# Reordering the mixer output projection, row transposes and router logits across the tensor, scalar and vector engines

A Trainium2 kernel in raw Bass, reviewed for correctness before it was run.

## The reference

~~~python
import jax, jax.numpy as jnp
from jax import lax
import numpy as np
D_MODEL = 1024
BATCH = 1
SEQ = 512
DEPTH = 2
GRID_W = 64
CTX_LEN = 256
N_MIXERS = 2
N_MLA_LAYERS = (DEPTH + 1) // 2
N_CONV_LAYERS = DEPTH // 2
MLA_HEADS = 8
QK_NOPE = 128
QK_ROPE = 64
QK_DIM = QK_NOPE + QK_ROPE
V_DIM = 128
Q_LORA = 384
KV_LORA = 256
ROPE_FREQS = QK_ROPE // 4
ROPE_THETA = 10000.0
ATTN_SCALE = QK_DIM ** -0.5
Q_BLOCK = 128
CONV_WIDTH = 3
N_EXPERTS = 16
EC_CAPACITY = 2
D_EXPERT = 1024
EPS = 1e-6
ADA_INIT = 0.5
kernel_name = "hybrid_mla_shortconv_ecmoe_dit"
def rmsnorm(x, g):
    xf = x.astype(jnp.float32)
    y = xf * lax.rsqrt(jnp.mean(xf * xf, axis=-1, keepdims=True) + EPS)
    return (y * g.astype(jnp.float32)).astype(x.dtype)
def modulate(x, g, shift, scale):
    return rmsnorm(x, g) * (1 + scale) + shift
def adaln(cond, w, b):
    m = jax.nn.silu(cond) @ w + b
    return jnp.split(m, 6, axis=-1)
def axial_rope_angles(n):
    rows = n // GRID_W
    row = jnp.broadcast_to(jnp.arange(rows, dtype=jnp.float32)[:, None], (rows, GRID_W)).reshape(-1)
    col = jnp.broadcast_to(jnp.arange(GRID_W, dtype=jnp.float32)[None, :], (rows, GRID_W)).reshape(-1)
    inv = ROPE_THETA ** (-jnp.arange(ROPE_FREQS, dtype=jnp.float32) / ROPE_FREQS)
    return jnp.stack([row, col], axis=-1)[:, :, None] * inv
def apply_axial_rope(x, ang):
    cos = jnp.cos(ang)[None, :, None].astype(x.dtype)
    sin = jnp.sin(ang)[None, :, None].astype(x.dtype)
    xr = x.reshape(x.shape[:-1] + (2, 2, ROPE_FREQS))
    x1, x2 = xr[..., 0, :], xr[..., 1, :]
    out = jnp.stack([x1 * cos - x2 * sin, x2 * cos + x1 * sin], axis=-2)
    return out.reshape(x.shape)
def mla_queries(q_lat, q_norm, w_qb, q_gain, ang):
    b, n, _ = q_lat.shape
    q = (rmsnorm(q_lat, q_norm) @ w_qb).reshape(b, n, MLA_HEADS, QK_DIM)
    q = rmsnorm(q, q_gain)
    if ang is not None:
        q = jnp.concatenate([q[..., :QK_NOPE], apply_axial_rope(q[..., QK_NOPE:], ang)], axis=-1)
    return q
def mla_keys_values(kv_lat, k_rope, kv_norm, w_kvb, k_gain, ang):
    b, n, _ = kv_lat.shape
    kv = (rmsnorm(kv_lat, kv_norm) @ w_kvb).reshape(b, n, MLA_HEADS, QK_NOPE + V_DIM)
    k_nope, v = kv[..., :QK_NOPE], kv[..., QK_NOPE:]
    k_pe = jnp.broadcast_to(k_rope[:, :, None, :], (b, n, MLA_HEADS, QK_ROPE))
    k = rmsnorm(jnp.concatenate([k_nope, k_pe], axis=-1), k_gain)
    if ang is not None:
        k = jnp.concatenate([k[..., :QK_NOPE], apply_axial_rope(k[..., QK_NOPE:], ang)], axis=-1)
    return k, v
def attend(q, k, v):
    s = jnp.einsum('bqhd,bkhd->bhqk', q, k, preferred_element_type=jnp.float32) * ATTN_SCALE
    p = jax.nn.softmax(s, axis=-1).astype(v.dtype)
    return jnp.einsum('bhqk,bkhv->bqhv', p, v)
def latent_attention(q, k, v):
    b, n, h, d = q.shape
    nb = n // Q_BLOCK
    qb = jnp.moveaxis(q.reshape(b, nb, Q_BLOCK, h, d), 1, 0)
    o = lax.map(lambda qi: attend(qi, k, v), qb)
    return jnp.moveaxis(o, 0, 1).reshape(b, n, h * V_DIM)
def short_conv_mixer(h, w_in, conv_w, w_out):
    b_gate, c_gate, val = jnp.split(h @ w_in, 3, axis=-1)
    u = c_gate * val
    y = lax.conv_general_dilated(
        u, conv_w[:, None, :].astype(u.dtype), window_strides=(1,),
        padding=((CONV_WIDTH // 2, CONV_WIDTH // 2),),
        dimension_numbers=('NWC', 'WIO', 'NWC'), feature_group_count=D_MODEL)
    return (b_gate * y) @ w_out
def ec_moe(h, w_router, w_gate, w_up, w_down):
    b, n, d = h.shape
    cap = EC_CAPACITY * n // N_EXPERTS
    logits = jnp.einsum('bnd,de->ben', h, w_router, preferred_element_type=jnp.float32)
    aff = jax.nn.softmax(logits, axis=1)
    g, idx = lax.top_k(aff, cap)
    xs = jax.vmap(lambda hb, ib: hb[ib])(h, idx)
    a = jnp.einsum('becd,edf->becf', xs, w_gate)
    u = jnp.einsum('becd,edf->becf', xs, w_up)
    y = jnp.einsum('becf,efd->becd', jax.nn.silu(a) * u, w_down) * g[..., None].astype(h.dtype)
    return jax.vmap(lambda yb, ib: jnp.zeros((n, d), yb.dtype).at[ib.reshape(-1)].add(yb.reshape(-1, d)))(y, idx)
def setup_inputs(seed: int = 0) -> dict:
    key = jax.random.key(seed)
    ks = jax.random.split(key, 24)
    def nrm(k, shape, scale):
        return jax.random.normal(k, shape, jnp.float32) * scale
    return {
        "x": nrm(ks[0], (BATCH, SEQ, D_MODEL), 1.0),
        "c": nrm(ks[1], (BATCH, D_MODEL), 1.0),
        "ctx": nrm(ks[2], (BATCH, CTX_LEN, D_MODEL), 1.0),
        "c_ctx": nrm(ks[3], (D_MODEL,), 1.0),
        "norm_mix": 1.0 + nrm(ks[4], (DEPTH, D_MODEL), 0.1),
        "norm_ffn": 1.0 + nrm(ks[5], (DEPTH, D_MODEL), 0.1),
        "ada_w": nrm(ks[6], (DEPTH, D_MODEL, 6 * D_MODEL), ADA_INIT * D_MODEL ** -0.5),
        "ada_b": nrm(ks[7], (DEPTH, 6 * D_MODEL), 0.01),
        "mla_w_in": nrm(ks[8], (N_MLA_LAYERS, D_MODEL, Q_LORA + KV_LORA + QK_ROPE), D_MODEL ** -0.5),
        "mla_q_norm": 1.0 + nrm(ks[9], (N_MLA_LAYERS, Q_LORA), 0.1),
        "mla_w_qb": nrm(ks[10], (N_MLA_LAYERS, Q_LORA, MLA_HEADS * QK_DIM), Q_LORA ** -0.5),
        "mla_kv_norm": 1.0 + nrm(ks[11], (N_MLA_LAYERS, KV_LORA), 0.1),
        "mla_w_kvb": nrm(ks[12], (N_MLA_LAYERS, KV_LORA, MLA_HEADS * (QK_NOPE + V_DIM)), KV_LORA ** -0.5),
        "mla_q_gain": 1.0 + nrm(ks[13], (N_MLA_LAYERS, QK_DIM), 0.1),
        "mla_k_gain": 1.0 + nrm(ks[14], (N_MLA_LAYERS, QK_DIM), 0.1),
        "mla_w_out": nrm(ks[15], (N_MLA_LAYERS, MLA_HEADS * V_DIM, D_MODEL), (MLA_HEADS * V_DIM) ** -0.5),
        "conv_w_in": nrm(ks[16], (N_CONV_LAYERS, D_MODEL, 3 * D_MODEL), D_MODEL ** -0.5),
        "conv_w": nrm(ks[17], (N_CONV_LAYERS, CONV_WIDTH, D_MODEL), CONV_WIDTH ** -0.5),
        "conv_w_out": nrm(ks[18], (N_CONV_LAYERS, D_MODEL, D_MODEL), D_MODEL ** -0.5),
        "router_w": nrm(ks[19], (DEPTH, D_MODEL, N_EXPERTS), D_MODEL ** -0.5),
        "exp_w_gate": nrm(ks[20], (DEPTH, N_EXPERTS, D_MODEL, D_EXPERT), D_MODEL ** -0.5),
        "exp_w_up": nrm(ks[21], (DEPTH, N_EXPERTS, D_MODEL, D_EXPERT), D_MODEL ** -0.5),
        "exp_w_down": nrm(ks[22], (DEPTH, N_EXPERTS, D_EXPERT, D_MODEL), D_EXPERT ** -0.5),
    }
def reference(x, c, ctx, c_ctx, norm_mix, norm_ffn, ada_w, ada_b,
              mla_w_in, mla_q_norm, mla_w_qb, mla_kv_norm, mla_w_kvb, mla_q_gain, mla_k_gain, mla_w_out,
              conv_w_in, conv_w, conv_w_out, router_w, exp_w_gate, exp_w_up, exp_w_down):
    b, n, _ = x.shape
    ang = axial_rope_angles(n)
    for i in range(DEPTH):
        m = i // N_MIXERS
        sh_m, sc_m, g_m, sh_f, sc_f, g_f = adaln(c[:, None, :], ada_w[i], ada_b[i])
        ctx_live = any(j % N_MIXERS == 0 for j in range(i + 1, DEPTH))
        ctx_read_here = (i % N_MIXERS == 0)
        if ctx_live or ctx_read_here:
            csh_m, csc_m, cg_m, csh_f, csc_f, cg_f = adaln(c_ctx[None, None, :], ada_w[i], ada_b[i])
            hc = modulate(ctx, norm_mix[i], csh_m, csc_m)
        hx = modulate(x, norm_mix[i], sh_m, sc_m)
        if i % N_MIXERS == 0:
            q_lat, kv_lat, k_rope = jnp.split(hx @ mla_w_in[m], [Q_LORA, Q_LORA + KV_LORA], axis=-1)
            qx = mla_queries(q_lat, mla_q_norm[m], mla_w_qb[m], mla_q_gain[m], ang)
            kx, vx = mla_keys_values(kv_lat, k_rope, mla_kv_norm[m], mla_w_kvb[m], mla_k_gain[m], ang)
            kv_lat_c, k_rope_c = jnp.split(hc @ mla_w_in[m][:, Q_LORA:], [KV_LORA], axis=-1)
            kc, vc = mla_keys_values(kv_lat_c, k_rope_c, mla_kv_norm[m], mla_w_kvb[m], mla_k_gain[m], None)
            ox = latent_attention(qx, jnp.concatenate([kc, kx], axis=1), jnp.concatenate([vc, vx], axis=1))
            x = x + g_m * (ox @ mla_w_out[m])
            if ctx_live:
                qc = mla_queries(hc @ mla_w_in[m][:, :Q_LORA], mla_q_norm[m], mla_w_qb[m], mla_q_gain[m], None)
                oc = attend(qc, kc, vc).reshape(b, ctx.shape[1], MLA_HEADS * V_DIM)
                ctx = ctx + cg_m * (oc @ mla_w_out[m])
        else:
            x = x + g_m * short_conv_mixer(hx, conv_w_in[m], conv_w[m], conv_w_out[m])
            if ctx_live:
                ctx = ctx + cg_m * short_conv_mixer(hc, conv_w_in[m], conv_w[m], conv_w_out[m])
        x = x + g_f * ec_moe(modulate(x, norm_ffn[i], sh_f, sc_f), router_w[i], exp_w_gate[i], exp_w_up[i], exp_w_down[i])
        if ctx_live:
            ctx = ctx + cg_f * ec_moe(modulate(ctx, norm_ffn[i], csh_f, csc_f), router_w[i], exp_w_gate[i], exp_w_up[i], exp_w_down[i])
    return x
_drawn_inputs = setup_inputs
def setup_inputs(seed=0):
    import zlib
    import numpy as np
    out = dict(_drawn_inputs(seed))
    spreads = {}
    factors = {'ctx': 4.267,
     'ada_b': 3.113,
     'mla_q_norm': 8.0,
     'mla_kv_norm': 5.673,
     'mla_q_gain': 8.0,
     'mla_k_gain': 8.0,
     'norm_ffn': 4.217}
    for name, (base, spread) in spreads.items():
        noise = np.random.default_rng([zlib.crc32(name.encode()), seed]).standard_normal(out[name].shape)
        drawn = base * np.exp(spread * noise) if base else spread * noise
        out[name] = __import__('jax').numpy.asarray(drawn.astype(out[name].dtype))
    for name, factor in factors.items():
        out[name] = (out[name] * factor).astype(out[name].dtype)
    return out
~~~

## The kernel before

This version passed the check below.

Parts that the change does not touch are left out, as marked.

~~~python
from contextlib import ExitStack
import numpy as np
import concourse.bass as bass
from concourse import mybir
F32 = mybir.dt.float32
U32 = mybir.dt.uint32
ALU = mybir.AluOpType
ACT = mybir.ActivationFunctionType
AX = mybir.AxisListType
P = 128
BANK = 512
GRID_W = 64
ROPE_THETA = 10000.0
EPS = 1e-6
EC_CAPACITY = 2
class Chain:
    def __init__(self, eng, sem):
        self.eng, self.sem, self.n = eng, sem, 0
    def link(self, ins):
        self.n = self.n + 1
        ins.then_inc(self.sem, 1)
        self.eng.wait_ge(self.sem, self.n)
# ... lines 23 to 31 left out
def build(nc, x, c, ctx, c_ctx, norm_mix, norm_ffn, ada_w, ada_b, mla_w_in, mla_q_norm, mla_w_qb,
          mla_kv_norm, mla_w_kvb, mla_q_gain, mla_k_gain, mla_w_out, conv_w_in, conv_w, conv_w_out,
          router_w, exp_w_gate, exp_w_up, exp_w_down, ident_in, rope_in, out):
    _, T, D = x.shape
    CX = ctx.shape[1]
    KEYS = CX + T
    KC = D // P
    XT, CT = T // P, CX // P
    NT = XT + CT
    QL, KVL = mla_q_norm.shape[1], mla_kv_norm.shape[1]
    QC, KVC = QL // P, KVL // P
    QK = mla_q_gain.shape[1]
    NOPE = P
    ROPE = QK - NOPE
    RF = ROPE // 4
    HEADS = mla_w_qb.shape[2] // QK
    PAIRS = HEADS // 2
    LAT = mla_w_in.shape[2]
    VD = mla_w_kvb.shape[2] // HEADS - NOPE
    E, FF = exp_w_gate.shape[1], exp_w_gate.shape[3]
    CAP = EC_CAPACITY * T // E
    SCALE = float(QK) ** -0.5
    HALF = D // 2
    SCR = KEYS // 2
    UNITS = 6 * D // BANK
    FIRST_UNITS = 4
    assert VD == P and D == FF == 2 * BANK and T == BANK and CAP * 2 == P and D == KC * P and LAT == QL + KVL + ROPE
    es = ExitStack()
    with es:
        def sb(name, cols, dt=F32, rows=P):
            return es.enter_context(nc.sbuf_tensor(name, [rows, cols], dt))[:, :]
        def sem(name):
            return es.enter_context(nc.semaphore(name))
        R = [sb(f"ring{n}", KC * FF) for n in range(3)]
        W = sb("work", 22528)
        PS = es.enter_context(nc.psum_tensor("ps", [P, 8, BANK], F32))
# ... lines 68 to 78 left out
        NR = 127
        V_NM, V_NF, V_ADA, V_QN, V_KVN, V_GQ, V_GK, V_CONV = 0, 16, 32, 96, 99, 101, 102, 103
# ... lines 81 to 108 left out
        xn_dram = nc.dram_tensor("xn_rows", (T, D), F32, kind="Internal").ap()
        mid_dram = nc.dram_tensor("mid_rows", (T, D), F32, kind="Internal").ap()
        parts_dram = [nc.dram_tensor(f"ada_parts{L}", (UNITS, P, BANK), F32, kind="Internal").ap() for L in range(2)]
# ... lines 112 to 204 left out
        TILES = [CT + t for t in range(XT)] + list(range(CT))
        PARTS = 4
        U0, U1 = (UNITS - FIRST_UNITS) // PAIRS, UNITS // PAIRS
        UP = U0 + U1
        T_BANKS = [0, 1, 3, 4, 5]
        ADA_BANKS = [2, 6]
        LAT_BANKS = [4, 2]
        PAIR_BANKS = [0, 2, 7, 7, 7]
        K_PARTS = [(0, 8), (8, 2 * NT)]
        PROJ_BANKS = [6, 7, 1, 3]
        BEHIND = {1: 2, 4: 3, 7: 4}
# ... lines 216 to 218 left out
        LATER = [(0, n) for n in range(FIRST_UNITS, UNITS)] + [(1, n) for n in range(UNITS)]
# ... lines 220 to 225 left out
        def _(sp):
# ... lines 227 to 234 left out
            for L in range(2):
                sp.dma_start(gate_mix[L], ada_b[L:L + 1, 2 * D:3 * D].to_broadcast([P, D])).then_inc(misc_in, 16)
                for h in range(2):
                    sp.dma_start(gate_ffn[L][64 * h:64 * h + 64, :],
                                  ada_b[L:L + 1, 5 * D + HALF * h:5 * D + HALF * (h + 1)].to_broadcast([64, HALF])
                                  ).then_inc(misc_in, 16)
                sp.dma_start(router[L], router_w[L].rearrange("(k p) e -> p k e", p=P)).then_inc(misc_in, 16)
            for h in range(2):
                sp.dma_start(rope_gain[:, h, :], (mla_q_gain, mla_k_gain)[h][:, NOPE:QK].to_broadcast([P, ROPE])).then_inc(misc_in, 16)
# ... lines 244 to 268 left out
            sp.wait_ge(unit_mm, UP * PAIRS)
            sp.dma_start(mla_out[1], mla_w_out[0, :, BANK:D].rearrange("(k p) n -> p k n", p=P)).then_inc(out_half_in, 16)
            sp.wait_ge(unit_stored[0], 16 * 3 * PAIRS)
            sp.wait_ge(unit_stored[1], 16 * 2 * PAIRS)
# ... lines 273 to 280 left out
            def stores(L):
                for t in range(XT):
# ... lines 283 to 285 left out
                    if L == 1 and t == XT - 1:
                        sp.wait_ge(mo_done[1], XT)
                        load_expert(exp_w_gate, wg1, 1, 1, wg1_in)
                    sp.wait_ge(x_new[L], t + 1)
                    sp.dma_start(acc_dram[L][t * P:(t + 1) * P, :], xres[L][:, t, :]).then_inc(acc_stored[L], 16)
                    sp.wait_ge(xn_ready[L], t + 1)
                    sp.dma_start(xn_dram[t * P:(t + 1) * P, :], xnt[:, t % 2, :]).then_inc((xn_st0, xn_st1)[t % 2][L], 16)
            def expert_stream(L):
                sp.wait_ge(xs_in0[L], 16)
# ... lines 295 to 310 left out
            sp.wait_ge(oT_ready, HEADS)
            sp.dma_start(xres[0], x[0].rearrange("(t p) d -> p t d", p=P)).then_inc(xres_in, 16)
            load_expert(exp_w_gate, wg, 0, 0, wg_in[0])
            sp.wait_ge(ada_sum, UNITS)
            load_parts(1, 0)
            stores(0)
            sp.wait_ge(mo_done[0], XT)
            load_expert(exp_w_up, wu, 0, 0, wu_in[0])
            load_expert(exp_w_down, wd, 0, 0, wd_in[0])
# ... lines 320 to 327 left out
            sp.wait_ge(scattered[0], 16 * E)
            sp.dma_start(xres[1], mid_dram.rearrange("(t p) d -> p t d", p=P)).then_inc(xres_in, 16)
            for h in range(2):
                load_conv(conv_w_in, w_cc, 1, h, cc_in[h])
# ... lines 332 to 342 left out
        def _(pe):
# ... lines 344 to 375 left out
            pe.wait_ge(silu_c, 1)
            tr(PS[:, 7, 0:2 * KC], cond_rows[0:2 * KC, :], ident[0:2 * KC, 0:2 * KC]).then_inc(setup_T, 1)
            def input_T(g):
                b = T_BANKS[g % 5]
# ... lines 380 to 391 left out
            pe.wait_ge(vec_in, 16 * 12)
            tr(PS[:, 7, P:P + NR], vec_rows[0:NR, :], ident[0:NR, 0:NR]).then_inc(setup_T, 1)
            pe.wait_ge(consts, 4)
            pe.wait_ge(setup_out, 2)
# ... lines 396 to 436 left out
            def pair(i):
# ... lines 438 to 473 left out
                for g, srcs in enumerate(groups):
# ... lines 475 to 487 left out
                    for q, src in enumerate(srcs):
                        last = tr(PS[:, 4 + g % 2, q * P:(q + 1) * P], src, ident)
                    last.then_inc(trn, 1)
                def scores(r):
# ... lines 492 to 499 left out
                    for h in range(2):
                        o = PS[:, 2 * (r % 2) + h, 0:SCR]
                        mm(o, qT[:, j, t * P:(t + 1) * P], kT[:, j, h * SCR:(h + 1) * SCR], start=True, stop=False)
                        last = mm(o, qTr[64 * j:64 * j + 64, t * P:(t + 1) * P],
                                  kTr[64 * j:64 * j + 64, h * SCR:(h + 1) * SCR], start=False, stop=True)
                    last.then_inc(s_done, 1)
                def probs_T(r):
# ... lines 507 to 509 left out
                    for q in range(NT):
                        last = tr(PS[:, 4 + q // 4, (q % 4) * P:(q % 4 + 1) * P], prob[:, r % 2, q * P:(q + 1) * P], ident)
                    last.then_inc(pT_done, 1)
                def values(j):
                    if j == 1:
                        pe.wait_ge(unit_copied, UP * i + UP)
                    pe.wait_ge(pT_a, 8 * i + 4 * j + 4)
                    pe.wait_ge(pT_d, 8 * i + 4 * j + 4)
                    for q in range(NT):
                        last = mm(PS[:, 6 + j, :], kvtok[:, q, 256 * j + NOPE:256 * j + NOPE + VD], pT[j][:, q, :],
                                  start=q == 0, stop=q == NT - 1)
                    last.then_inc(pv_done, 1)
                for r in range(2 * XT):
                    scores(r)
                    if r >= 1:
                        probs_T(r - 1)
                    if r in BEHIND:
                        unit(BEHIND[r])
                    if r == 5:
                        values(0)
                probs_T(2 * XT - 1)
                values(1)
            first_then_loop(pe, pair, PAIRS)
            def mixer_out(L):
                pe.wait_ge(mixw_in[L], 16)
                if L == 0:
                    pe.wait_ge(oT_ready, HEADS)
                else:
                    pe.wait_ge(z_ready, KC)
                for t in range(XT + 2):
                    if t < XT:
                        if t >= 2:
                            pe.wait_ge(x_std[L], t - 1)
                        for h in range(2):
                            if L == 0 and t == 0 and h == 1:
                                pe.wait_ge(out_half_in, 16)
                            for k in range(KC):
                                last = mm(PS[:, 2 * (t % 2) + h, :], mixT[L][:, k, t * P:(t + 1) * P],
                                          w_out[L][h][:, k, :], start=k == 0, stop=k == KC - 1)
                        last.then_inc(mo_done[L], 1)
                    if L == 0 and t < 2:
                        for g in later_units(t):
                            ada_collect(g)
                    if 1 <= t <= XT:
                        v = t - 1
                        pe.wait_ge(xn_ready[L], v + 1)
                        pe.wait_ge(hf_a[L], v)
                        pe.wait_ge(hf_d[L], v)
                        for k in range(KC):
                            last = tr(PS[:, 4 + k // 4, (k % 4) * P:(k % 4 + 1) * P], xnt[:, v % 2, k * P:(k + 1) * P], ident)
                        last.then_inc(xnT[L], 1)
                    if 2 <= t <= XT + 1:
                        v = t - 2
                        pe.wait_ge(hf_a[L], v + 1)
                        for k in range(KC):
                            if k == KC // 2:
                                pe.wait_ge(hf_d[L], v + 1)
                            last = mm(PS[:, 6, v * E:(v + 1) * E], hfT[:, v % 2, k * P:(k + 1) * P], router[L][:, k, :],
                                      start=k == 0, stop=k == KC - 1)
                        last.then_inc(lg_done[L], 1)
                pe.wait_ge(lg_aff[L], 1)
                for t in range(XT):
                    last = tr(PS[0:E, 7, t * P:(t + 1) * P], aff[:, t, :], ident)
                last.then_inc(affT_ps[L], 1)
                pe.wait_ge(slots_f[L], 1)
                tr(PS[:, 7, 0:E], slots_i, ident[0:E, 0:E])
                tr(PS[:, 7, E:2 * E], slots_v, ident[0:E, 0:E]).then_inc(slots_T[L], 1)
            def experts(L):
                def rows_T(i, s):
                    pe.wait_ge((xs_in0, xs_in1)[s][L], 16 * i + 16)
                    wait(pe, xs_mod[L], 2 * i + s)
                    for q in range(4):
                        last = tr(PS[:, 4, q * P:(q + 1) * P], xs[:, s, q * P:(q + 1) * P], ident)
                    last.then_inc(xs_T[L], 1)
                def halves(bank, lhsT, w, done):
                    for k in range(KC):
                        lhs = lhsT[:, (k % 4) * P + 64 * (k // 4):(k % 4) * P + 64 * (k // 4) + 64]
                        for h in range(2):
                            last = mm(PS[64 * h:64 * h + 64, bank, :], lhs, w[:, k, h * BANK:(h + 1) * BANK],
                                      start=k == 0, stop=k == KC - 1)
                    last.then_inc(done, 1)
                def ring_loads(e):
                    return 1 if isinstance(e, int) and e == 0 else e
                def two_experts(i):
                    for s in range(2):
                        e = 2 * i + s
                        pe.wait_ge(xs_mod[L], e + 1)
                        ahead = isinstance(e, int) and e == 1
                        if ahead:
                            pe.wait_ge(wg1_in, 16 * PARTS * (L + 1))
# ... lines 600 to 608 left out
                        halves(1, xsT[:, s, :], wu1 if ahead else wu, up_mm[L])
                        if not (isinstance(e, int) and e == E - 1):
                            rows_T(i + s, 1 - s)
                        pe.wait_ge(hid_ok[L], e + 1)
                        wait(pe, hidT_ok[L], e)
                        for q in range(4):
                            last = tr(PS[:, 3, q * P:(q + 1) * P], hid[:, q * P:(q + 1) * P], ident)
                        last.then_inc(hid_T[L], 1)
                        pe.wait_ge(wd_in[L], 16 * PARTS * (e + 1))
                        pe.wait_ge(hidT_ok[L], e + 1)
                        wait(pe, y_ok[L], e)
                        halves(2, hidT, wd, down_mm[L])
                rows_T(0, 0)
                first_then_loop(pe, two_experts, E // 2, last=1)
            mixer_out(0)
            experts(0)
            pe.wait_ge(xn_in, NT + XT)
            for g in range(KC):
                if g >= 4:
                    pe.wait_ge(inT_a, KC + g - 3)
                for t in range(XT):
                    last = tr(PS[:, g % 4, t * P:(t + 1) * P], xnc[:, t, g * P:(g + 1) * P], ident)
                last.then_inc(inT, 1)
            pe.wait_ge(inT_a, 2 * KC)
# ... lines 633 to 646 left out
        def _(act):
# ... lines 648 to 650 left out
            act.dma_start(cond_rows[KC:2 * KC, :], c_ctx.rearrange("(k p) -> k p", p=P)).then_inc(cond_in, 16)
            act.dma_start(ident, ident_in).then_inc(cond_in, 16)
            vecs = [(V_NM, norm_mix.rearrange("a (k p) -> (a k) p", p=P)), (V_NF, norm_ffn.rearrange("a (k p) -> (a k) p", p=P)),
                    (V_QN, mla_q_norm.rearrange("a (k p) -> (a k) p", p=P)), (V_KVN, mla_kv_norm.rearrange("a (k p) -> (a k) p", p=P)),
# ... lines 655 to 670 left out
            act.wait_ge(consts, 3)
            f(stat[:, 8:8 + NT], stat[:, 0:NT], ACT.Sqrt, bias=eps, scale=1.0 / D).then_inc(std_in, 1)
            def ada_copy(u):
                act.wait_ge(ada_main, u + 1)
# ... lines 675 to 677 left out
            for u in range(FIRST_UNITS):
                ada_copy(u)
            act.wait_ge(mod_ready, 1)
            for g in range(KC):
                act.wait_ge(inT, g + 1)
                f(hT[:, g, CX:KEYS], PS[:, T_BANKS[g % 5], :], ACT.Identity, bias=modv[0][0][:, 0, g, 0:1],
                  scale=scl[0][0][:, g, 0:1]).then_inc(inT_a, 1)
            for n, j in enumerate(TILES):
                act.wait_ge(lat_done, n + 1)
# ... lines 687 to 698 left out
                if j >= CT:
                    f(stat[:, 40 + j:41 + j], stat[:, 16 + j:17 + j], ACT.Sqrt, bias=eps, scale=1.0 / QL)
                f(stat[:, 48 + j:49 + j], stat[:, 24 + j:25 + j], ACT.Sqrt, bias=eps, scale=1.0 / KVL).then_inc(lat_std, 1)
            act.wait_ge(lat_n, NT)
            def pair(i):
# ... lines 704 to 714 left out
                act.wait_ge(proj_d, 5 * i + 2)
                f(sqq, qtok.rearrange("p t (h n) -> p (t h) n", h=2), ACT.Square).then_inc(sq_ready, 1)
                take(4)
                act.wait_ge(ss_ready, 3 * i + 1)
                f(smal[:, 40:48], smal[:, 32:40], ACT.Sqrt, bias=eps, scale=1.0 / QK).then_inc(std_ready, 1)
                copy_unit(0)
                take(6)
                def square_k(m):
# ... lines 723 to 725 left out
                    f(sqk[:, lo:hi, :], kvtok.rearrange("p t (h n) -> p (t h) n", h=2)[:, lo:hi, 0:NOPE],
                      ACT.Square).then_inc(sq_ready, 1)
                def root_k(m):
                    act.wait_ge(ss_ready, 3 * i + 2 + m)
                    lo, hi = K_PARTS[m]
                    f(smal[:, 16 + lo:16 + hi], smal[:, lo:hi], ACT.Sqrt, bias=eps, scale=1.0 / QK).then_inc(std_ready, 1)
                square_k(0)
                take(8)
# ... lines 734 to 737 left out
                for g in (0, 2, 4, 6):
                    act.wait_ge(trn, 8 * i + g + 1)
                    if g == 0:
                        ins = f(qT[:, 0, :], PS[:, 4, :], ACT.Copy, scale=gqk)
                    elif g == 2:
                        ins = f(qTr, PS[:, 4, :], ACT.Copy)
                    elif g == 4:
                        ins = f(kT[:, 1, 0:BANK], PS[:, 4, :], ACT.Copy)
                    else:
                        ins = f(kTr[:, 0:BANK], PS[:, 4, :], ACT.Copy)
                    ins.then_inc(trn_a, 1)
                def take_pT(r):
                    act.wait_ge(pT_done, 8 * i + r + 1)
                    f(pT[r // XT][:, 0:4, (r % XT) * P:(r % XT + 1) * P], PS[:, 4, :].rearrange("p (a b) -> p a b", a=4),
                      ACT.Copy).then_inc(pT_a, 1)
                def take_o(j):
                    act.wait_ge(pv_done, 2 * i + j + 1)
                    f(oT[:, bass.ds(2 * i + j, 1), :].rearrange("p a t -> p (a t)"), PS[:, 6 + j, :], ACT.Copy).then_inc(oT_ready, 1)
                for r in range(2 * XT):
                    if r == 6:
                        take_o(0)
                    if r >= 1:
                        take_pT(r - 1)
                    act.wait_ge(nmax, 8 * i + r + 1)
                    f(prob[:, r % 2, :].rearrange("p (a b) -> p a b", a=2), PS[:, 2 * (r % 2):2 * (r % 2) + 2, 0:SCR], ACT.Exp,
                      bias=stat[:, 64 + r % 2:65 + r % 2], scale=SCALE,
                      accum_out=stat[:, 68 + r % 2:69 + r % 2]).then_inc(exp_done, 1)
                    if r in BEHIND:
                        copy_unit(BEHIND[r])
                take_pT(2 * XT - 1)
                take_o(1)
            first_then_loop(act, pair, PAIRS)
            def router_part(L):
                for t in range(XT + 1):
                    if t < XT:
                        act.wait_ge(x_new[L], t + 1)
                        own.link(f(PS[:, 2 * (t % 2):2 * (t % 2) + 2, :], xres[L][:, t, :].rearrange("p (a b) -> p a b", a=2), ACT.Square, accum_out=stat[:, t:t + 1]))
                        f(stat[:, 8 + t:9 + t], stat[:, t:t + 1], ACT.Sqrt, bias=eps, scale=1.0 / D).then_inc(x_std[L], 1)
                    if t >= 1:
                        w = t - 1
                        act.wait_ge(xnT[L], w + 1)
                        act.wait_ge(mod_ready, (2, 4)[L])
                        if w >= 2:
                            act.wait_ge(lg_done[L], w - 1)
                        for k in range(KC // 2):
                            last = f(hfT[:, w % 2, k * P:(k + 1) * P], PS[:, 4, k * P:(k + 1) * P], ACT.Identity,
                                     bias=modv[L][1][:, 0, k, 0:1], scale=scl[L][1][:, k, 0:1])
                        last.then_inc(hf_a[L], 1)
                act.wait_ge(lg_neg[L], 1)
                f(probs, probs, ACT.Exp).then_inc(lg_exp[L], 1)
            def experts(L):
                def expert(e):
                    act.wait_ge(gate_mm[L], e + 1)
                    wait(act, hid_ok[L], e)
                    f(silu_a, PS[:, 0, :], ACT.Silu).then_inc(silu_ok[L], 1)
                    act.wait_ge(hid_T[L], e + 1)
                    wait(act, down_mm[L], e)
                    f(hidT, PS[:, 3, :], ACT.Copy).then_inc(hidT_ok[L], 1)
                first_then_loop(act, expert, E)
            router_part(0)
            experts(0)
            f(stat[:, 95:96], eps, ACT.Sqrt)
            act.wait_ge(xres_in, 32)
            for t in range(XT):
                own.link(f(junk, xres[1][:, t, :], ACT.Square, accum_out=stat[:, t:t + 1]))
            f(stat[:, 8:8 + XT], stat[:, 0:XT], ACT.Sqrt, bias=eps, scale=1.0 / D).then_inc(std_in, 1)
            for g in range(KC):
                act.wait_ge(inT, 12 + g + 1)
                f(hT1[:, g, :], PS[:, g % 4, :], ACT.Identity, bias=modv[1][0][:, 0, g, 0:1],
                  scale=scl[1][0][:, g, 0:1]).then_inc(inT_a, 1)
            for n in range(KC):
                act.wait_ge(conv_mm, n + 1)
                if n >= 2:
                    act.wait_ge(z_ready, n - 1)
                f(c_sb[:, n % 2, :], PS[:, 3 * (n % 2) + 1, :], ACT.Copy).then_inc(c_copied, 1)
# ... lines 813 to 816 left out
        def _(dve):
            v = nc.vector
            own = Chain(dve, dve_step)
            v.memset(cond_T, 0.0).then_inc(consts, 1)
            v.memset(eps, EPS).then_inc(consts, 1)
            dve.wait_ge(cond_in, 48)
            v.tensor_reduce(sel2, ident.rearrange("p (a b) -> p b a", a=4)[:, 0:2, :], AX.X, ALU.add).then_inc(consts, 1)
            dve.wait_ge(consts, 3)
            v.tensor_copy(selx, sel2[:, 0:1].to_broadcast([P, P])).then_inc(consts, 1)
            dve.wait_ge(setup_T, 1)
            v.tensor_copy(cond_T[:, :, 0:2], PS[:, 7, 0:2 * KC].rearrange("p (r k) -> p k r", r=2)).then_inc(setup_out, 1)
            dve.wait_ge(std_in, 1)
            own.link(v.reciprocal(stat[:, 8:8 + NT], stat[:, 8:8 + NT]))
            for j in range(NT):
                v.tensor_scalar(rows_in[:, j, :], rows_in[:, j, :], stat[:, 8 + j:9 + j], None, ALU.mult).then_inc(xn_in, 1)
            dve.wait_ge(setup_T, 2)
            v.tensor_copy(vec[:, 0:NR], PS[:, 7, P:P + NR]).then_inc(setup_out, 1)
# ... lines 834 to 837 left out
            def ada_take(u):
# ... lines 839 to 841 left out
                if n == 2:
                    g = gate_mix[L][:, half * BANK:(half + 1) * BANK]
                    v.tensor_tensor(g, PS[:, b, :], g, ALU.add).then_inc(ada_out, 1)
                elif n == 5:
                    g = gate_ffn[L][64 * half:64 * half + 64, :]
                    v.tensor_tensor(g, PS[64 * half:64 * half + 64, b, :], g, ALU.add).then_inc(ada_out, 1)
                else:
                    m, kind = n // 3, n % 3
                    v.tensor_tensor(modv[L][m][:, kind, 4 * half:4 * half + 4, :],
                                    PS[:, b, 0:8].rearrange("p (k r) -> p k r", r=2),
                                    col(V_ADA + 32 * L + 16 * m + KC * kind + 4 * half, 4, 2), ALU.add).then_inc(ada_out, 1)
                    if kind == 1 and half == 1:
                        dve.wait_ge(ada_out, u + 1)
                        v.scalar_tensor_tensor(out=scl[L][m], in0=modv[L][m][:, 1], scalar=1.0,
                                               in1=col((V_NM, V_NF)[m] + KC * L, KC, 2), op0=ALU.add,
                                               op1=ALU.mult).then_inc(mod_ready, 1)
            for u in range(FIRST_UNITS):
                ada_take(u)
            dve.wait_ge(mod_ready, 1)
            for g in range(KC, 12):
                dve.wait_ge(inT, g + 1)
# ... lines 863 to 905 left out
            STEPS_IN_PAIR = 5 + 4 * XT
            def pair(i):
# ... lines 908 to 914 left out
                dve.wait_ge(sq_ready, 3 * i + 1)
                v.tensor_reduce(smal[:, 32:40], sqq, AX.X, ALU.add).then_inc(ss_ready, 1)
                take(5)
                dve.wait_ge(std_ready, 3 * i + 1)
# ... lines 919 to 932 left out
                def sum_k(m):
                    lo, hi = K_PARTS[m]
                    ss = smal[:, lo:hi]
                    dve.wait_ge(sq_ready, 3 * i + 2 + m)
                    own.link(v.tensor_reduce(ss, sqk[:, lo:hi, :], AX.X, ALU.add))
                    v.tensor_tensor(ss.rearrange("p (t h) -> p t h", h=2), ss.rearrange("p (t h) -> p t h", h=2),
                                    stat[:, 32 + lo // 2:32 + hi // 2].unsqueeze(2).to_broadcast([P, (hi - lo) // 2, 2]),
                                    ALU.add).then_inc(ss_ready, 1)
                def scale_k(m):
                    lo, hi = K_PARTS[m]
                    dve.wait_ge(std_ready, 3 * i + 2 + m)
                    v.reciprocal(smal[:, 16 + lo:16 + hi], smal[:, 16 + lo:16 + hi]).then_inc(rk_ready, 1)
                    dve.wait_ge(rk_ready, 2 * i + 1 + m)
                    kk = kvtok.rearrange("p t (h n) -> p (t h) n", h=2)[:, lo:hi, 0:NOPE]
# ... lines 947 to 953 left out
                for g in (1, 3, 5, 7):
                    dve.wait_ge(trn, 8 * i + g + 1)
                    if g == 1:
                        ins = v.tensor_scalar(qT[:, 1, :], PS[:, 5, :], gqk, None, ALU.mult)
                    elif g == 3:
                        ins = v.tensor_copy(kT[:, 0, 0:BANK], PS[:, 5, :])
# ... lines 960 to 964 left out
                def norm(r):
                    dve.wait_ge(exp_done, 8 * i + r + 1)
                    own.link(v.reciprocal(stat[:, 70 + r % 2:71 + r % 2], stat[:, 68 + r % 2:69 + r % 2]))
                    v.tensor_scalar(prob[:, r % 2, :], prob[:, r % 2, :], stat[:, 70 + r % 2:71 + r % 2], None,
                                    ALU.mult).then_inc(p_norm, 1)
                def top(r):
                    dve.wait_ge(s_done, 8 * i + r + 1)
                    own.link(v.tensor_reduce(stat[:, 66 + r % 2:67 + r % 2], PS[:, 2 * (r % 2):2 * (r % 2) + 2, 0:SCR], AX.XY, ALU.max))
                    v.tensor_scalar(stat[:, 64 + r % 2:65 + r % 2], stat[:, 66 + r % 2:67 + r % 2], -SCALE, None,
                                    ALU.mult).then_inc(nmax, 1)
                def take_pT(r):
                    dve.wait_ge(pT_done, 8 * i + r + 1)
                    v.tensor_copy(pT[r // XT][:, 4:6, (r % XT) * P:(r % XT + 1) * P],
                                  PS[:, 5, 0:2 * P].rearrange("p (a b) -> p a b", a=2)).then_inc(pT_d, 1)
                for r in range(2 * XT):
                    if r >= 1:
                        norm(r - 1)
                    top(r)
                    if r >= 1:
                        take_pT(r - 1)
                norm(2 * XT - 1)
                take_pT(2 * XT - 1)
            first_then_loop(dve, pair, PAIRS)
            own.n = base + STEPS_IN_PAIR * PAIRS
            def router_part(L):
                if L == 0:
                    dve.wait_ge(xres_in, 16)
                for t in range(XT + 1):
                    if L == 0 and t == 0:
                        for u in later_units(0):
                            ada_take(u)
                        dve.wait_ge(ada_out, UNITS)
                    if t < XT:
                        dve.wait_ge(mo_done[L], t + 1)
                        own.link(v.tensor_tensor(mo_tmp.rearrange("p (a b) -> p a b", a=2), PS[:, 2 * (t % 2):2 * (t % 2) + 2, :],
                                                 gate_mix[L].rearrange("p (a b) -> p a b", a=2), ALU.mult))
                        v.tensor_tensor(xres[L][:, t, :], xres[L][:, t, :], mo_tmp, ALU.add).then_inc(x_new[L], 1)
                    if L == 0 and t == 1:
                        for u in later_units(1):
                            ada_take(u)
                        dve.wait_ge(mod_ready, 4)
                    if t >= 1:
                        w = t - 1
                        dve.wait_ge(xnT[L], w + 1)
                        if w >= 2:
                            dve.wait_ge(lg_done[L], w - 1)
                        for k in range(KC // 2, KC):
                            last = v.tensor_scalar(hfT[:, w % 2, k * P:(k + 1) * P], PS[:, 5, (k - 4) * P:(k - 3) * P],
                                                   scl[L][1][:, k, 0:1], modv[L][1][:, 0, k, 0:1], ALU.mult, ALU.add)
                        last.then_inc(hf_d[L], 1)
                    if t < XT:
                        dve.wait_ge(x_std[L], t + 1)
                        if t >= 2:
                            dve.wait_ge(xnT[L], t - 1)
                            dve.wait_ge((xn_st0, xn_st1)[t % 2][L], 16 * (t // 2))
                        own.link(v.reciprocal(stat[:, 8 + t:9 + t], stat[:, 8 + t:9 + t]))
                        v.tensor_scalar(xnt[:, t % 2, :], xres[L][:, t, :], stat[:, 8 + t:9 + t], None, ALU.mult).then_inc(xn_ready[L], 1)
                p4 = probs.rearrange("p (t e) -> p t e", e=E)
                l4 = PS[:, 6, 0:XT * E].rearrange("p (t e) -> p t e", e=E)
                dve.wait_ge(lg_done[L], XT)
                own.link(v.tensor_reduce(stat[:, 80:80 + XT], l4, AX.X, ALU.max))
                v.tensor_tensor(p4, l4, stat[:, 80:80 + XT].unsqueeze(2).to_broadcast([P, XT, E]), ALU.subtract).then_inc(lg_neg[L], 1)
                dve.wait_ge(lg_exp[L], 1)
                own.link(v.tensor_reduce(stat[:, 84:84 + XT], p4, AX.X, ALU.add))
                own.link(v.reciprocal(stat[:, 88:88 + XT], stat[:, 84:84 + XT]))
                v.tensor_tensor(aff, p4, stat[:, 88:88 + XT].unsqueeze(2).to_broadcast([P, XT, E]), ALU.mult).then_inc(lg_aff[L], 1)
                dve.wait_ge(affT_ps[L], 1)
                own.link(v.tensor_copy(affT[:, 0:T], PS[0:E, 7, :]))
                for r in range(CAP // 8):
                    now, nxt = (affT[:, (r + m) % 2 * T:((r + m) % 2 + 1) * T] for m in range(2))
                    best = top_v[:, 8 * r:8 * r + 8]
                    own.link(v.max(best, now))
                    v.max_index(top_i[:, 8 * r:8 * r + 8], best, now)
                    if r < CAP // 8 - 1:
                        own.link(v.match_replace(nxt, best, now, -1.0))
                    else:
                        own.link(v.tensor_copy(slots_v[:, 0:CAP], top_v))
                v.tensor_copy(slots_v[:, CAP:P], top_v)
                v.tensor_scalar(slots_i[:, 0:CAP], top_i, 2.0, None, ALU.mult)
                own.link(v.tensor_scalar(slots_i[:, CAP:P], top_i, 2.0, 1.0, ALU.mult, ALU.add))
                dve.sem_inc(slots_f[L], 1)
                dve.wait_ge(slots_T[L], 1)
                v.tensor_copy(row_no, PS[:, 7, 0:E])
                v.tensor_copy(gate_e, PS[:, 7, E:2 * E]).then_inc(slots_ready[L], 1)
            def experts(L):
                A, B = scl[L][1], modv[L][1]
                def modulate(e, s):
# ... lines 1052 to 1056 left out
                    v.tensor_tensor(xsT[:, s, :].rearrange("p (q h m) -> p q h m", q=4, h=2),
                                    xs_m.rearrange("p (q h m) -> p q h m", q=4, h=2), b, ALU.add).then_inc(xs_mod[L], 1)
                def two_experts(i):
                    own.n = base + 2 * i
                    for s in range(2):
# ... lines 1062 to 1065 left out
                        v.tensor_tensor(hid, silu_a, PS[:, 1, :], ALU.mult).then_inc(hid_ok[L], 1)
                        if not (isinstance(e, int) and e == E - 1):
                            modulate(e + 1, 1 - s)
                        dve.wait_ge(down_mm[L], e + 1)
# ... lines 1070 to 1078 left out
            dve.wait_ge(std_in, 2)
            own.link(v.reciprocal(stat[:, 8:8 + XT], stat[:, 8:8 + XT]))
            for t in range(XT):
                v.tensor_scalar(xnc[:, t, :], xres[1][:, t, :], stat[:, 8 + t:9 + t], None, ALU.mult).then_inc(xn_in, 1)
            v.memset(u_pad[:, 0:1], 0.0)
            own.link(v.memset(u_pad[:, T + 1:T + 2], 0.0))
# ... lines 1085 to 1097 left out
        def _(pool):
# ... lines 1099 to 1102 left out
            def pair(i):
# ... lines 1104 to 1110 left out
                own.link(g.tensor_tensor(t8[1], q5[:, :, :, 0, :], c8[1], ALU.mult))
                g.tensor_tensor(o5[:, :, :, 1, :], t8[0], t8[1], ALU.add).then_inc(qrot_p, 1)
                pool.wait_ge(rk_ready, 2 * i + 2)
                g.tensor_tensor(kr_s.rearrange("p t (h n) -> p t h n", h=2),
# ... lines 1115 to 1119 left out
            def experts(L):
# ... lines 1121 to 1129 left out
                def two_experts(i):
                    for s in range(2):
# ... lines 1132 to 1140 left out
                        g.indirect_dma_start(out=acc_half, out_offset=bass.IndirectOffsetOnAxis(ap=row_out, axis=0),
                                             in_=y_s[:, s, :], in_offset=None, compute_op=ALU.add).then_inc(scattered[L], 16)
                pool.wait_ge(slots_ready[L], 1)
                pool.wait_ge(acc_stored[L], 16 * XT)
                pool.wait_ge(xn_st0[L], 16 * XT // 2)
                pool.wait_ge(xn_st1[L], 16 * XT // 2)
                gather(0, 0)
                gather(1, 1)
# ... lines 1149 to 1151 left out
_INS = ["x", "c", "ctx", "c_ctx", "norm_mix", "norm_ffn", "ada_w", "ada_b", "mla_w_in", "mla_q_norm", "mla_w_qb",
# ... lines 1153 to 1160 left out
def kernel(**inputs):
# ... lines 1162 to 1168 left out
    for name, a in host.items():
        arrays[f"in_{name}_dram"] = a
        args.append(nc.dram_tensor(f"in_{name}_dram", a.shape, mybir.dt.from_np(a.dtype), kind="ExternalInput").ap())
    args.append(nc.dram_tensor("out_0_dram", host["x"].shape, F32, kind="ExternalOutput").ap())
# ... lines 1173 to 1176 left out
~~~

## The change

The change tightens the software pipeline between the mixer's output product and the router. The tensor engine now transposes the previous row tile between the two halves of the current product, and issues that tile's logits at the end of the same trip. The scalar and vector engines finish one tile completely, through its modulated transpose, before starting the next. This removes the extra skewed trip and should shorten the tail before routing.

~~~diff
--- before.py
+++ after.py
@@ -535,39 +535,45 @@
                 if L == 0:
                     pe.wait_ge(oT_ready, HEADS)
                 else:
                     pe.wait_ge(z_ready, KC)
-                for t in range(XT + 2):
-                    if t < XT:
-                        if t >= 2:
-                            pe.wait_ge(x_std[L], t - 1)
-                        for h in range(2):
-                            if L == 0 and t == 0 and h == 1:
-                                pe.wait_ge(out_half_in, 16)
-                            for k in range(KC):
-                                last = mm(PS[:, 2 * (t % 2) + h, :], mixT[L][:, k, t * P:(t + 1) * P],
-                                          w_out[L][h][:, k, :], start=k == 0, stop=k == KC - 1)
+                def product(t, h):
+                    if L == 0 and t == 0 and h == 1:
+                        pe.wait_ge(out_half_in, 16)
+                    for k in range(KC):
+                        last = mm(PS[:, 2 * (t % 2) + h, :], mixT[L][:, k, t * P:(t + 1) * P],
+                                  w_out[L][h][:, k, :], start=k == 0, stop=k == KC - 1)
+                    if h == 1:
                         last.then_inc(mo_done[L], 1)
+                def rows_T(v):
+                    pe.wait_ge(xn_ready[L], v + 1)
+                    pe.wait_ge(hf_a[L], v)
+                    pe.wait_ge(hf_d[L], v)
+                    for k in range(KC):
+                        last = tr(PS[:, 4 + k // 4, (k % 4) * P:(k % 4 + 1) * P], xnt[:, v % 2, k * P:(k + 1) * P], ident)
+                    last.then_inc(xnT[L], 1)
+                def logits(v):
+                    pe.wait_ge(hf_a[L], v + 1)
+                    for k in range(KC):
+                        if k == KC // 2:
+                            pe.wait_ge(hf_d[L], v + 1)
+                        last = mm(PS[:, 6, v * E:(v + 1) * E], hfT[:, v % 2, k * P:(k + 1) * P], router[L][:, k, :],
+                                  start=k == 0, stop=k == KC - 1)
+                    last.then_inc(lg_done[L], 1)
+                for t in range(XT):
+                    if t >= 2:
+                        pe.wait_ge(x_std[L], t - 1)
+                    product(t, 0)
+                    if t >= 1:
+                        rows_T(t - 1)
+                    product(t, 1)
                     if L == 0 and t < 2:
                         for g in later_units(t):
                             ada_collect(g)
-                    if 1 <= t <= XT:
-                        v = t - 1
-                        pe.wait_ge(xn_ready[L], v + 1)
-                        pe.wait_ge(hf_a[L], v)
-                        pe.wait_ge(hf_d[L], v)
-                        for k in range(KC):
-                            last = tr(PS[:, 4 + k // 4, (k % 4) * P:(k % 4 + 1) * P], xnt[:, v % 2, k * P:(k + 1) * P], ident)
-                        last.then_inc(xnT[L], 1)
-                    if 2 <= t <= XT + 1:
-                        v = t - 2
-                        pe.wait_ge(hf_a[L], v + 1)
-                        for k in range(KC):
-                            if k == KC // 2:
-                                pe.wait_ge(hf_d[L], v + 1)
-                            last = mm(PS[:, 6, v * E:(v + 1) * E], hfT[:, v % 2, k * P:(k + 1) * P], router[L][:, k, :],
-                                      start=k == 0, stop=k == KC - 1)
-                        last.then_inc(lg_done[L], 1)
+                    if t >= 1:
+                        logits(t - 1)
+                rows_T(XT - 1)
+                logits(XT - 1)
                 pe.wait_ge(lg_aff[L], 1)
                 for t in range(XT):
                     last = tr(PS[0:E, 7, t * P:(t + 1) * P], aff[:, t, :], ident)
                 last.then_inc(affT_ps[L], 1)
@@ -767,23 +773,20 @@
                 take_pT(2 * XT - 1)
                 take_o(1)
             first_then_loop(act, pair, PAIRS)
             def router_part(L):
-                for t in range(XT + 1):
-                    if t < XT:
-                        act.wait_ge(x_new[L], t + 1)
-                        own.link(f(PS[:, 2 * (t % 2):2 * (t % 2) + 2, :], xres[L][:, t, :].rearrange("p (a b) -> p a b", a=2), ACT.Square, accum_out=stat[:, t:t + 1]))
-                        f(stat[:, 8 + t:9 + t], stat[:, t:t + 1], ACT.Sqrt, bias=eps, scale=1.0 / D).then_inc(x_std[L], 1)
-                    if t >= 1:
-                        w = t - 1
-                        act.wait_ge(xnT[L], w + 1)
-                        act.wait_ge(mod_ready, (2, 4)[L])
-                        if w >= 2:
-                            act.wait_ge(lg_done[L], w - 1)
-                        for k in range(KC // 2):
-                            last = f(hfT[:, w % 2, k * P:(k + 1) * P], PS[:, 4, k * P:(k + 1) * P], ACT.Identity,
-                                     bias=modv[L][1][:, 0, k, 0:1], scale=scl[L][1][:, k, 0:1])
-                        last.then_inc(hf_a[L], 1)
+                for t in range(XT):
+                    act.wait_ge(x_new[L], t + 1)
+                    own.link(f(PS[:, 2 * (t % 2):2 * (t % 2) + 2, :], xres[L][:, t, :].rearrange("p (a b) -> p a b", a=2), ACT.Square, accum_out=stat[:, t:t + 1]))
+                    f(stat[:, 8 + t:9 + t], stat[:, t:t + 1], ACT.Sqrt, bias=eps, scale=1.0 / D).then_inc(x_std[L], 1)
+                    act.wait_ge(xnT[L], t + 1)
+                    act.wait_ge(mod_ready, (2, 4)[L])
+                    if t >= 2:
+                        act.wait_ge(lg_done[L], t - 1)
+                    for k in range(KC // 2):
+                        last = f(hfT[:, t % 2, k * P:(k + 1) * P], PS[:, 4, k * P:(k + 1) * P], ACT.Identity,
+                                 bias=modv[L][1][:, 0, k, 0:1], scale=scl[L][1][:, k, 0:1])
+                    last.then_inc(hf_a[L], 1)
                 act.wait_ge(lg_neg[L], 1)
                 f(probs, probs, ACT.Exp).then_inc(lg_exp[L], 1)
             def experts(L):
                 def expert(e):
@@ -988,38 +991,34 @@
             own.n = base + STEPS_IN_PAIR * PAIRS
             def router_part(L):
                 if L == 0:
                     dve.wait_ge(xres_in, 16)
-                for t in range(XT + 1):
+                for t in range(XT):
                     if L == 0 and t == 0:
                         for u in later_units(0):
                             ada_take(u)
                         dve.wait_ge(ada_out, UNITS)
-                    if t < XT:
-                        dve.wait_ge(mo_done[L], t + 1)
-                        own.link(v.tensor_tensor(mo_tmp.rearrange("p (a b) -> p a b", a=2), PS[:, 2 * (t % 2):2 * (t % 2) + 2, :],
-                                                 gate_mix[L].rearrange("p (a b) -> p a b", a=2), ALU.mult))
-                        v.tensor_tensor(xres[L][:, t, :], xres[L][:, t, :], mo_tmp, ALU.add).then_inc(x_new[L], 1)
+                    dve.wait_ge(mo_done[L], t + 1)
+                    own.link(v.tensor_tensor(mo_tmp.rearrange("p (a b) -> p a b", a=2), PS[:, 2 * (t % 2):2 * (t % 2) + 2, :],
+                                             gate_mix[L].rearrange("p (a b) -> p a b", a=2), ALU.mult))
+                    v.tensor_tensor(xres[L][:, t, :], xres[L][:, t, :], mo_tmp, ALU.add).then_inc(x_new[L], 1)
+                    dve.wait_ge(x_std[L], t + 1)
+                    if t >= 2:
+                        dve.wait_ge(xnT[L], t - 1)
+                        dve.wait_ge((xn_st0, xn_st1)[t % 2][L], 16 * (t // 2))
+                    own.link(v.reciprocal(stat[:, 8 + t:9 + t], stat[:, 8 + t:9 + t]))
+                    v.tensor_scalar(xnt[:, t % 2, :], xres[L][:, t, :], stat[:, 8 + t:9 + t], None, ALU.mult).then_inc(xn_ready[L], 1)
                     if L == 0 and t == 1:
                         for u in later_units(1):
                             ada_take(u)
                         dve.wait_ge(mod_ready, 4)
-                    if t >= 1:
-                        w = t - 1
-                        dve.wait_ge(xnT[L], w + 1)
-                        if w >= 2:
-                            dve.wait_ge(lg_done[L], w - 1)
-                        for k in range(KC // 2, KC):
-                            last = v.tensor_scalar(hfT[:, w % 2, k * P:(k + 1) * P], PS[:, 5, (k - 4) * P:(k - 3) * P],
-                                                   scl[L][1][:, k, 0:1], modv[L][1][:, 0, k, 0:1], ALU.mult, ALU.add)
-                        last.then_inc(hf_d[L], 1)
-                    if t < XT:
-                        dve.wait_ge(x_std[L], t + 1)
-                        if t >= 2:
-                            dve.wait_ge(xnT[L], t - 1)
-                            dve.wait_ge((xn_st0, xn_st1)[t % 2][L], 16 * (t // 2))
-                        own.link(v.reciprocal(stat[:, 8 + t:9 + t], stat[:, 8 + t:9 + t]))
-                        v.tensor_scalar(xnt[:, t % 2, :], xres[L][:, t, :], stat[:, 8 + t:9 + t], None, ALU.mult).then_inc(xn_ready[L], 1)
+                    dve.wait_ge(xnT[L], t + 1)
+                    if t >= 2:
+                        dve.wait_ge(lg_done[L], t - 1)
+                    for k in range(KC // 2, KC):
+                        last = v.tensor_scalar(hfT[:, t % 2, k * P:(k + 1) * P], PS[:, 5, (k - 4) * P:(k - 3) * P],
+                                               scl[L][1][:, k, 0:1], modv[L][1][:, 0, k, 0:1], ALU.mult, ALU.add)
+                    last.then_inc(hf_d[L], 1)
                 p4 = probs.rearrange("p (t e) -> p t e", e=E)
                 l4 = PS[:, 6, 0:XT * E].rearrange("p (t e) -> p t e", e=E)
                 dve.wait_ge(lg_done[L], XT)
                 own.link(v.tensor_reduce(stat[:, 80:80 + XT], l4, AX.X, ALU.max))
~~~

## The check

The check is the build for the chip, then a run in the instruction-level simulator with its race detector on. The run must end, and the outputs must be finite and agree with the reference within bounds. The ways it can end:

A. it passes
B. a data race: two accesses to the same memory (SBUF, PSUM or DRAM) that nothing orders, a PSUM bank conflict among them
C. a semaphore race: a wait that different increments can meet, or an increment or clear that is not ordered with a wait and can change what the wait sees
D. deadlock or hang: instructions wait on each other for ever, whether the build finds the cycle, the simulator stops, or the run times out
E. NaN or inf turns up in an output or on the way
F. wrong values: finite, but they differ from the reference by more than the check allows
G. a read of memory that was never written or still holds another tile's data, or an access out of bounds
H. the build refuses the kernel: no space, an operand or instruction that the hardware rules do not allow, or a check of the builder such as low-precision accumulation
I. the chip stops the program with an error

## The review, before the run

**Bank 6: adaLN sums against logits (L = 0, t = 1).** This is the riskiest place. On PE, trip 1 now runs `product(1, 0)`, `rows_T(0)`, `product(1, 1)`, `ada_collect` for units 12 to 23, then `logits(0)`. `logits(0)` writes `PS[:, 6, 0:16]` behind `hf_a >= 1` and `hf_d >= 1`.

Before the change, DVE produced `hf_d = 1` only after `ada_take` over `later_units(1)` and `dve.wait_ge(mod_ready, 4)`. That wait therefore also meant that every sum had been read out of PSUM. Now `hf_d = 1` comes from DVE trip 0, and the takes sit in trip 1 behind `mo_done >= 2` and `x_std >= 2`. Both waits of `logits(0)` can be met with the last sums still unread.

`ada_collect` and the line that sets `b` in `ada_take` are left out, so the bank must be inferred from the old order.
- Banks 0/1: `product(2)` waited only for `x_std >= 1`, which does not cover the takes.
- Banks 4/5: the old `rows_T(0)` waited only for `xn_ready >= 1`, which does not cover them either.
- Banks 2/3: `product(1)` had no wait after the first eight collects.
- Banks 6 and 7 remain natural. `b` is a variable, and `ADA_BANKS = [2, 6]` names 6 as well.

With two alternating banks, the last collect can at most know that the sum two units earlier was taken. One of units 22 and 23 is then in bank 6. DVE reads it as `PS[64 * half:64 * half + 64, b, :]` while PE writes columns 0:16 on all partitions. The bytes overlap and no semaphore orders the two. The PSUM page of the Trainium skill also calls concurrent PE and VectorE access to one bank and quadrant a collision. Keeping every late sum out of bank 6, or a PE wait on `ada_out` before `logits(0)`, would make it safe. The visible code has no such wait.

**SBUF held by the late parts.** `xnT = 1` now precedes the second batch of collects, so `hfT[:, 0]` and `xnt[:, 1]` are written earlier than before. If the parts buffer aliases either, that is a second race. The layout is not shown.

**Deadlock.** DVE trip 0 waits for `xnT >= 1`. PE gives it in trip 1 after `xn_ready >= 1`, before the second batch. DVE trip 1 reaches the takes after `x_std >= 2`. ACT gives that once trip 0 is through, needing `x_new >= 2`, `xnT >= 1` and `mod_ready >= 2`. `xnT >= 2` comes from PE trip 2 after `x_std >= 1`. The epilogue needs `xn_ready >= 4` and `hf >= 3`, then 4. No cycle was found.

**Product banks 0 to 3.** `product(t)` for t >= 2 waits for `x_std >= t - 1`, after the DVE read and the ACT square into the same banks. `mo_done` rises once per tile, at h == 1, and PE order covers h == 0. Safe.

**Banks 4/5.** `rows_T(v)` waits for `hf_a >= v` and `hf_d >= v`. Safe.

**hfT and xnt slots.** Writers of `hfT[t % 2]` wait for `lg_done >= t - 1`, and `xnt` waits for `xnT >= t - 1` plus its store. Safe.

**scl[0][1] on DVE at t = 0.** There is no `mod_ready` wait here any more. `dve.wait_ge(ada_out, UNITS)` and the later `own.link` waits follow that write in DVE order, so it is covered. For L = 1 the `mod_ready >= 4` wait was passed earlier.

**Counts.** Each tile still gives one `x_new`, `x_std`, `xn_ready`, `xnT`, `hf_a`, `hf_d` and `lg_done`: four per layer. The `own` links are two per tile on DVE and one on ACT, as before.

**Numerics.** Operands, shapes and accumulation order are unchanged. Each logits group finishes before the next starts in bank 6.

Least trust: `logits(t - 1)` at L = 0, t = 1.

A 0.20, B 0.71, C 0.02, D 0.03, E 0.01, F 0.02, G 0.01, H 0.00, I 0.00

Forecast: B.

## The result

The version failed with a data race.

~~~text
PsumBankConflict: PSUM bank conflict (core 0): DVE READ(ps) and the earlier PE WRITE(ps) both use PSUM bank 6, partitions 0-31, and nothing orders them: the earlier instruction is PE instruction #1050 and engine DVE is only synchronized with PE instructions through #1041. Two engines may not access one 2048-byte PSUM bank within the same 32-partition quadrant at the same time, reads included and whether or not their bytes overlap (here partitions 0-127 on PE and 0-63 on DVE): the bank is one single-ported RAM per partition and the hardware does not arbitrate. On trn2 the NEFF runs to completion and NRT reports TRAINIUM_NC_ERROR_TYPE_PSUM_COLLISION (NRT_EXEC_COMPLETED_WITH_ERR, code 1004), a colliding read can return corrupted data and a colliding Activation or DVE write is mostly dropped; measured for every pairing of a PE write, an Activation read or write and a DVE read or write in one block, clean across quadrants and across banks. Order the two with a semaphore wait, or put them on different banks. (neuron-cc's scheduler fences such pairs, in a pass concourse does not run; Tile serializes the accesses to each PSUM bank.)
Prior Instruction I-1428 :  PE Matmult out=[dt.float32@ps_set+3072:[[4096, 128], [1, 16]]] in=[dt.float32@router0_set+112:[[128, 128], [1, 16]], dt.float32@work_set+9088:[[22528, 128], [1, 128]]] start_tensor_calc=False stop_tensor_calc=True tile_size=(128, 128) tile_position=(0, 0)  update:S[lg_done0]++1
Current Instruction I-3915 : DVE TensorTensor wait:S[ada_sum]>=23 out=[dt.float32@gate_ffn1_set:[[512, 64], [1, 512]]] in=[dt.float32@ps_set+3072:[[4096, 64], [1, 512]], dt.float32@gate_ffn1_set:[[512, 64], [1, 512]]] op=AluOpType.add  update:S[ada_out]++1
~~~

## The repair

A later version passed the same check. Against the failing version:

~~~diff
--- before.py
+++ after.py
@@ -546,18 +546,20 @@
                         last.then_inc(mo_done[L], 1)
                 def rows_T(v):
                     pe.wait_ge(xn_ready[L], v + 1)
                     pe.wait_ge(hf_a[L], v)
                     pe.wait_ge(hf_d[L], v)
                     for k in range(KC):
                         last = tr(PS[:, 4 + k // 4, (k % 4) * P:(k % 4 + 1) * P], xnt[:, v % 2, k * P:(k + 1) * P], ident)
                     last.then_inc(xnT[L], 1)
                 def logits(v):
+                    if L == 0 and v == 0:
+                        pe.wait_ge(ada_out, 2 * UNITS)
                     pe.wait_ge(hf_a[L], v + 1)
                     for k in range(KC):
                         if k == KC // 2:
                             pe.wait_ge(hf_d[L], v + 1)
                         last = mm(PS[:, 6, v * E:(v + 1) * E], hfT[:, v % 2, k * P:(k + 1) * P], router[L][:, k, :],
                                   start=k == 0, stop=k == KC - 1)
                     last.then_inc(lg_done[L], 1)
                 for t in range(XT):
                     if t >= 2:
~~~

## Why

The message names both parties. The PE write goes to `ps_set+3072`; 3072 / 512 = 6, so it is bank 6, columns 0 to 15, hence v = 0. It reads `router0_set+112`; 112 / 16 = 7, so it is k = 7, the last of the eight matmuls of `logits(0)` in layer 0. It also increments `lg_done0`.

The DVE read feeds `gate_ffn1_set` over 64 partitions starting at 0. That is the `n == 5` branch of `ada_take` for layer 1, half 0. With UNITS = 12 its unit number is 12 + 2·5 + 0 = 22, which agrees with its wait `S[ada_sum]>=23`. Unit 22 belongs to the second batch, `later_units(1)`.

**What ordered them before.** In the old DVE loop, trip 1 ran the second batch of takes and `dve.wait_ge(mod_ready, 4)`. Only then did it write `hfT` for tile 0 (`hf_d` = 1) and publish `xn_ready` = 2. The old PE ran `logits(0)` in trip 2, after the transposes of tile 1, which wait for `xn_ready >= 2` and `hf_d >= 1`. So all eight matmuls came after every take. Nothing said this was a bank 6 guard; it followed from the skew.

**What the change did.** On PE, `logits(t - 1)` at t = 1 now follows directly after the second batch of `ada_collect`, with no transposes of tile 1 in between. On DVE, `hf_d` = 1 is now given at the end of trip 0, while the takes stand in trip 1. ACT likewise gives `hf_a` = 1 in its trip 0. Both waits of `logits(0)` can therefore be met before DVE has taken unit 22. The collects precede `logits(0)` in PE order, but only DVE's read frees the bank.

The tool reports the write at PE #1050 and DVE synchronized only through #1041. If each matmul and each of these two collects is one instruction and waits are not counted, the eight matmuls that end at #1050 start at #1043, which leaves #1042 for unit 23 and #1041 for unit 22. The body of the collect is left out, so this is an inference.

**The repair.** These lines remove the fault:

`if L == 0 and v == 0:`
`pe.wait_ge(ada_out, 2 * UNITS)`

Each `ada_take` increments `ada_out` once, in every branch. The count of 24 is thus reached only when all 24 sums, unit 22 included, have been read from PSUM. PE program order carries the guarantee on to `logits(1)` to `logits(3)`. Layer 1 has no takes and needs no wait.

No cycle arises. The collects and `product(1, 1)` stand before `logits(0)` in PE code, and the DVE takes need nothing later than those from PE. The wait orders the actual reader against the writer, so it cures the fault rather than silencing the check. The diff holds nothing else, and the rest of the reordering passes with it.

**Not settled.** The rule that puts a late unit in a bank is left out; only unit 22 in bank 6 is proved. The output shows one conflict; other late sums in bank 6 may have been exposed too. What the wait costs in time is not run.

## On a chip

Yes. By the PSUM page of the Trainium skill, a PE write and a VectorE read of one bank and quadrant at once raise a collision error (status 1004), and the read can return wrong data. By the code alone it is harmful even without simultaneous access: logits written first replace columns 0 to 15 of the unread sum, which then go into layer 1's feed-forward gate for partitions 0 to 63.

## The review in hindsight

The review was right, and it named the place, `logits(t - 1)` at L = 0, t = 1. The step that decided it was asking which DVE trip gives `hf_d` = 1: "Now `hf_d = 1` comes from DVE trip 0, and the takes sit in trip 1". It then inferred the bank without the hidden lines, by arguing that the passing version would already have raced in banks 0 to 5. For banks 2 and 3 the reason it gives covers only the first eight collects, not units 12 to 23, so that exclusion is incomplete. Its "One of units 22 and 23 is then in bank 6" matches the tool message, whose DVE read is that of unit 22.

There is another small flaw. It credits the old order to the `hf_d` wait inside the logits. That wait stands at `k == KC // 2` and guards only the last four matmuls. The first four were covered because the old trip 2 transposed tile 1 first, behind `xn_ready >= 2` and `hf_d >= 1`.

The second suspicion, an alias of `hfT` or `xnt` with the parts buffer, is not borne out. The repair leaves those writes as early as they were, and the repaired version passed.

## What to carry to other kernels

When a software pipeline loses its skew, list for each moved wait everything that its increment used to come after, not only the value it announces. A semaphore that guarded a PSUM bank by accident stops guarding it when the increment moves ahead of the bank's last read. For each bank shared by two uses, look for a wait by the next writer on a count that the last reader itself increments.
